# A change to a kernel

A Trainium2 kernel in Tile. Each change is traced through the code before it is run; then its result is given, and at the end why.

## The inputs

From the reference program:

~~~python
D_MODEL = 1024
BATCH = 1
SEQ = 512
DEPTH = 2
N_MIXERS = 3
N_SSD_LAYERS = (DEPTH + 2) // N_MIXERS
N_S5_LAYERS = (DEPTH + 1) // N_MIXERS
N_DSA_LAYERS = DEPTH // N_MIXERS
NORM_EPS = 1e-6
FFN_DIM = 2816
SSD_INNER = 2 * D_MODEL
SSD_HEAD_DIM = 64
SSD_HEADS = SSD_INNER // SSD_HEAD_DIM
SSD_GROUPS = 8
SSD_HEADS_PER_GROUP = SSD_HEADS // SSD_GROUPS
SSD_STATE = 128
SSD_CONV = 4
SSD_CONV_DIM = SSD_INNER + 2 * SSD_GROUPS * SSD_STATE
SSD_PROJ = SSD_INNER + SSD_CONV_DIM + SSD_HEADS
SCAN_CHUNK_MAX = 256
S5_GROUP_WIDTH = 16
S5_GROUPS = D_MODEL // S5_GROUP_WIDTH
S5_STATE = 64
ATTN_HEADS = 16
ATTN_HEAD_DIM = D_MODEL // ATTN_HEADS
IDX_HEADS = 8
IDX_DIM = 64
TOPK_MAX = 256
QUERY_BLOCK = 128
ROPE_THETA = 10000.0
DSA_Q = ATTN_HEADS * ATTN_HEAD_DIM
DSA_PROJ = DSA_SPLITS[-1] + IDX_HEADS
kernel_name = "hybrid_ssd_s5_dsa_macaron"
~~~

The reference program's inputs, by name, type and shape:

~~~text
x: float32 [1, 512, 1024]
ffn1_norm: float32 [2, 1024]
ffn1_w_in: float32 [2, 1024, 5632]
ffn1_w_out: float32 [2, 2816, 1024]
mix_norm: float32 [2, 1024]
ffn2_norm: float32 [2, 1024]
ffn2_w_in: float32 [2, 1024, 5632]
ffn2_w_out: float32 [2, 2816, 1024]
ssd_in_proj: float32 [1, 1024, 6176]
ssd_conv_w: float32 [1, 4, 4096]
ssd_conv_b: float32 [1, 4096]
ssd_dt_bias: float32 [1, 32]
ssd_a_log: float32 [1, 32]
ssd_d: float32 [1, 32]
ssd_gate_norm: float32 [1, 2048]
ssd_out_proj: float32 [1, 2048, 1024]
s5_b_re: float32 [1, 64, 64, 16]
s5_b_im: float32 [1, 64, 64, 16]
s5_c_re: float32 [1, 64, 16, 64]
s5_c_im: float32 [1, 64, 16, 64]
s5_lam_re: float32 [1, 64, 64]
s5_lam_im: float32 [1, 64, 64]
s5_log_step: float32 [1, 64]
s5_d: float32 [1, 1024]
s5_glu_w: float32 [1, 1024, 2048]
s5_glu_b: float32 [1, 2048]
dsa_in_proj: float32 [0, 1024, 1736]
dsa_out_proj: float32 [0, 1024, 1024]
final_norm: float32 [1024]
~~~

## The kernel

This version passes the check below. Parts that the changes do not touch are left out, as marked.

~~~python
import math
from contextlib import ExitStack
import concourse.bass as bass
import concourse.tile as tile
from concourse import mybir
from concourse.masks import make_identity
from concourse._compat import with_exitstack
F32 = mybir.dt.float32
F32R = mybir.dt.float32r
I32 = mybir.dt.int32
AF = mybir.ActivationFunctionType
OP = mybir.AluOpType
AX = mybir.AxisListType
T = 512
D = 1024
KD = 8
FF = 2816
FT = 22
# ... lines 19 to 22 left out
MAN = {mybir.EngineType.PE}
STAGES = ["f1_0", "ssd", "f2_0", "f1_1", "s5", "f2_1"]
@with_exitstack
def trunk_kernel(ctx, tc, x, ffn1_norm, ffn1_w_in, ffn1_w_out, mix_norm, ffn2_norm, ffn2_w_in, ffn2_w_out,
# ... lines 27 to 30 left out
    V, S, G, PE = nc.vector, nc.scalar, nc.gpsimd, nc.tensor
    const = ctx.enter_context(tc.tile_pool(name="const", bufs=1))
    wpool = ctx.enter_context(tc.tile_pool(name="wpool", bufs=3))
    hpool = ctx.enter_context(tc.tile_pool(name="hpool", bufs=8))
    work = ctx.enter_context(tc.tile_pool(name="work", bufs=2))
    psum = ctx.enter_context(tc.tile_pool(name="psum", bufs=4, space=bass.MemoryType.PSUM))
    dram = ctx.enter_context(tc.tile_pool(name="dram", bufs=1, space=bass.MemoryType.DRAM))
    def mm_ps():
        return psum.tile([128, 512], F32, tag="mm", name="mm", bufs=4)
    def aux_ps():
        return psum.tile([128, 512], F32, tag="aux", name="aux", bufs=4)
    def paced(dst, src):
        tc.keep_in_program_order(nc.sync.dma_start(dst, src))
    def rows_ap(src, r0, n, w=128):
        return bass.AP(tensor=src.tensor, offset=src.offset + r0 * w, ap=[[w, n], [1, w]])
# ... lines 46 to 56 left out
    xT = [const.tile([128, T], F32, name=f"xT{d}") for d in range(KD)]
    pre_es, xin_es = ExitStack(), ExitStack()
    pre = pre_es.enter_context(tc.tile_pool(name="pre0", bufs=2))
    xin = xin_es.enter_context(tc.tile_pool(name="xin", bufs=1))
    xt4 = xin.tile([128, 4, D], F32, name="xt4")
    def x_in(j, eng):
        js = slice(j * 256, j * 256 + 256)
        tc.keep_in_program_order(eng.dma_start(xt4[:, :, js], x[0].rearrange("(t p) d -> p t d", p=128)[:, :, js]))
    vrow = [xin.tile([n, 128], F32, name=f"vrow{i}") for i, n in enumerate((104, 128, 18, 16))]
    cols = [const.tile([128, v.shape[0]], F32, name=f"cols{i}") for i, v in enumerate(vrow)]
    C = {"f1": (3, 0), "cw": (1, 0), "sd": (2, 0), "dtb": (2, 16), "al": (2, 17)}
    def cols_of(i):
        n = vrow[i].shape[0]
        p = aux_ps()
        PE.transpose(p[:, :n], vrow[i], ident[0:n, 0:n])
# ... lines 72 to 76 left out
    for nm, src, n in (("mix", mix_norm, 16), ("f2", ffn2_norm, 16), ("fin", final_norm, 8),
                       ("gn", ssd_gate_norm, 16), ("cb", ssd_conv_b, 32), ("gb", s5_glu_b, 16)):
        G.dma_start(vrow[0][r:r + n], rows_ap(src, 0, n))
        C[nm] = (0, r)
        r += n
    G.dma_start(vrow[1], rows_ap(ssd_conv_w, 0, 128))
    sdr = xin.tile([16, 2], F32, name="sdr")
    G.dma_start(sdr, rows_ap(ssd_d, 0, 16, 2))
    for i, src in enumerate((ssd_dt_bias, ssd_a_log)):
        G.dma_start(vrow[2][16 + i:17 + i].rearrange("a (q h) -> a q h", q=4),
                    bass.AP(tensor=src.tensor, offset=src.offset, ap=[[32, 1], [0, 4], [1, 32]]))
# ... lines 88 to 91 left out
    def col(nm, j=0, n=1):
        i, r0 = C[nm]
        return cols[i][:, r0 + j:r0 + j + n]
    def both(*fs):
        return lambda: [f() for f in fs]
    def newton_rsqrt(ps4, n, scale):
        v = work.tile([128, 16], F32, name="nw_v")[:, :n]
        hv = work.tile([128, 16], F32, name="nw_h")[:, :n]
        y = work.tile([128, 16], F32, name="nw_y")[:, :n]
        a = work.tile([128, 16], F32, name="nw_a")[:, :n]
        V.tensor_scalar(v, ps4, scale, EPS, op0=OP.mult, op1=OP.add)
        V.tensor_scalar(hv, v, -0.5, None, op0=OP.mult)
        V.tensor_scalar(a.bitcast(I32), v.bitcast(I32), 1, None, op0=OP.logical_shift_right)
        V.tensor_scalar(y.bitcast(I32), a.bitcast(I32), -1, 0x5f3759df, op0=OP.mult, op1=OP.add)
        for _ in range(3):
# ... lines 107 to 110 left out
    def compact_sum(accs, p=None, first=True, last=True):
        p = p or aux_ps()
        for i, acc in enumerate(accs):
            for c in range(4):
                for q in range(4):
                    PE.matmul(p[q * 32:(q + 1) * 32, c:c + 1], acc[:, c * 128 + q * 32:c * 128 + q * 32 + 32],
                              ones[:, 0:1], start=first and i == 0 and c == 0, stop=last and i == len(accs) - 1,
                              skip_group_check=True)
        return p
    def bcast_rows(y4):
        p = aux_ps()
        for c in range(4):
            PE.transpose(p[:, c * 128:(c + 1) * 128], y4[:, c:c + 1].to_broadcast([128, 128]), ident)
        return p
    class Prep:
        def __init__(self, kind, gain, sink=None):
            self.kind, self.gain, self.sink = kind, gain, sink
            self.H, self.L = [None] * KD, [None] * KD
            self.acc = None
            self.later = []
        def square(self, d):
            sq = work.tile([128, T], F32, name="sq")
            S.activation(sq, xT[d], AF.Square)
            if d == 0:
                self.acc = work.tile([128, T], F32, name="acc", bufs=1)
                V.tensor_copy(self.acc, sq)
            elif d < KD - 1:
                V.tensor_tensor(self.acc, self.acc, sq, op=OP.add)
            else:
                self.sq = sq
        def take(self, d):
            g = col(self.gain[0], self.gain[1] + d)
            if self.kind == "hilo":
                h = hpool.tile([128, T], F32R, name="hH")
                S.activation(h, xT[d], AF.Copy, scale=g)
                lo = hpool.tile([128, T], F32R, name="hL")
                V.scalar_tensor_tensor(lo, xT[d], g, h.bitcast(F32), op0=OP.mult, op1=OP.subtract)
                self.H[d], self.L[d] = h, lo
                self.square(d)
            else:
                self.square(d)
                self.later.append(self.sink(d, g))
        def sums(self):
            self.ps = compact_sum([self.acc, self.sq])
        def flush(self):
            while self.later:
                self.later.pop(0)()
# ... lines 158 to 164 stand in the diff
        i = (eng or nc.sync).dma_start(st, src.rearrange("(k p) c -> p k c", p=128))
        return st, i
    def load_w(src, kt, eng=None):
        return split_w(fetch_w(src, kt, eng)[0], kt)
    def split_w(st, kt):
        hi = wpool.tile([128, KD, 128], F32R, name="whi", bufs=3)[:, :kt]
        S.copy(hi, st)
        lo = wpool.tile([128, KD, 128], F32R, name="wlo", bufs=3)[:, :kt]
        V.tensor_tensor(lo, st, hi.bitcast(F32), op=OP.subtract)
        return hi, lo
    def proj(ps, w, H, L, first=True, last=True):
        hi, lo = w
        n = len(H)
        for k in range(n):
            PE.matmul(ps, hi[:, k], H[k], start=first and k == 0, stop=False)
            PE.matmul(ps, hi[:, k], L[k], start=False, stop=False)
            PE.matmul(ps, lo[:, k], H[k], start=False, stop=last and k == n - 1)
    def ffn(pr, w_in, w_out, nxt, fill=(), ready=(), done=(), pad=0):
        fill, ready, done = list(fill), list(ready), list(done)
        def pop():
            if fill:
                fill.pop(0)()
        with tc.tile_pool(name="ffn", bufs=2) as fp:
            if pad:
                fp.tile([128, pad // 4], F32, name="pad", bufs=1)
            for a, b in PARTS:
                AH, AL = [], []
                for f in range(a, b):
                    if done:
                        pg, pu = done.pop(0)
                    else:
                        pg, pu = mm_ps(), mm_ps()
                        wg = ready.pop(0) if ready else load_w(w_in[:, f * 128:(f + 1) * 128], KD)
                        proj(pg, wg, pr.H, pr.L)
                        if f == 0:
                            pr.sums()
                        wu = ready.pop(0) if ready else load_w(w_in[:, FF + f * 128:FF + (f + 1) * 128], KD)
                        proj(pu, wu, pr.H, pr.L)
                        if f == 0:
                            pr.finish()
                    gt = fp.tile([128, T], F32, name="gt")
                    V.tensor_tensor(gt, pg, pr.rbc, op=OP.mult)
                    S.activation(gt, gt, AF.Silu)
                    up = fp.tile([128, T], F32, name="up")
                    V.tensor_tensor(up, pu, pr.rbc, op=OP.mult)
                    V.tensor_tensor(up, up, gt, op=OP.mult)
                    ah = fp.tile([128, T], F32R, name="ah", bufs=8)
                    S.copy(ah, up)
                    al = fp.tile([128, T], F32R, name="al", bufs=8)
                    V.tensor_tensor(al, up, ah.bitcast(F32), op=OP.subtract)
                    AH.append(ah)
                    AL.append(al)
                    pop()
                for d in range(KD):
                    po = mm_ps()
                    proj(po, load_w(w_out[a * 128:b * 128, d * 128:(d + 1) * 128], b - a), AH, AL)
                    V.scalar_tensor_tensor(xT[d], po, 0.5, xT[d], op0=OP.mult, op1=OP.add)
                    if b == FT:
                        nxt.flush()
                        nxt.take(d)
                    pop()
            while fill:
                fill.pop(0)()
        nxt.flush()
# ... lines 229 to 234 stand in the diff
            sc = es.enter_context(tc.tile_pool(name="ssdc", bufs=1))
            sp = es.enter_context(tc.tile_pool(name="ssd", bufs=2))
            sp.tile([128, 24], F32, name="pad", bufs=1)
            def dec2():
                m = sp.tile([128, 2, T], F32, name="dec")
                return m[:, 0], m[:, 1]
            wd = wpool.tile([128, KD, 128], F32, name="wst", bufs=4)
            nc.sync.dma_start(wd[:, :, 0:32], w_in[:, 6144:6176].rearrange("(k p) c -> p k c", p=128))
            for q in range(1, 4):
                G.tensor_copy(wd[:, :, q * 32:(q + 1) * 32], wd[:, :, 0:32])
            pd = mm_ps()
            proj(pd, split_w(wd, KD), pr.H, pr.L)
            pr.sums()
            pf = mm_ps()
            proj(pf, load_w(w_in[:, 4096:4224], KD), pr.H, pr.L)
            pr.finish()
            v = sp.tile([128, T], F32, name="y")
            V.tensor_tensor(v, pd, pr.rbc, op=OP.mult)
            V.tensor_scalar(v, v, col("dtb"), None, op0=OP.add)
            ax, ex = dec2()
            V.scalar_tensor_tensor(ax, v, -1.0, v, op0=OP.mult, op1=OP.max)
            S.activation(ex, ax, AF.Exp, scale=-1.0)
            w1 = sp.tile([128, T], F32, name="cv")
            V.tensor_scalar(w1, ex, 1.0, None, op0=OP.add)
            ln = sp.tile([128, T], F32, name="y")
            S.activation(ln, w1, AF.Ln)
            rw, dt = dec2()
            S.activation(rw, ln, AF.Exp, scale=-1.0)
            V.scalar_tensor_tensor(w1, w1, -1.0, ex, op0=OP.add, op1=OP.subtract)
            V.tensor_tensor(w1, w1, rw, op=OP.mult)
            V.scalar_tensor_tensor(dt, v, 0.0, ln, op0=OP.max, op1=OP.add)
            V.tensor_tensor(dt, dt, w1, op=OP.subtract)
            acol = sc.tile([128, 1], F32, name="acol")
            S.activation(acol, col("al"), AF.Exp)
            V.tensor_scalar(acol, acol, -1.0, None, op0=OP.mult)
# ... lines 270 to 291 left out
            def cs_rows(dst, h, parts):
                n = dst.shape[-1]
                G.dma_start(dst, bass.AP(tensor=d_cs.tensor, offset=d_cs.offset + h * T + T - n,
                                         ap=[[0, parts]] + [[T, k] for k in dst.shape[1:-1]] + [[1, n]]))
# ... lines 296 to 299 left out
            def dt_tok():
                ptk = aux_ps()
                for c in range(4):
                    PE.transpose(ptk[:, c * 128:(c + 1) * 128], pack[:, c * 128:(c + 1) * 128], ident)
                V.tensor_copy(tok.rearrange("p a b -> p (a b)"), ptk)
                pds = aux_ps()
                PE.matmul(pds[:, :128], ones[0:32], dd.rearrange("p a b -> p (a b)"), start=True, stop=True)
                V.tensor_copy(decS.rearrange("p a b -> p (a b)"), pds[:, :128])
            def conv(ct):
                c0 = 2048 + ct * 128
                p = pf
                if ct != 16:
                    p = mm_ps()
                    proj(p, load_w(w_in[:, c0:c0 + 128], KD), pr.H, pr.L)
                raws.append(raws.pop(0))
                raw = raws[0]
                V.tensor_tensor(raw[:, 4:], p, pr.rbc, op=OP.mult)
                cv = sp.tile([128, T], F32, name="cv")
                S.activation(cv, raw[:, 1:T + 1], AF.Copy, scale=col("cw", ct))
                for j in range(1, 4):
                    V.scalar_tensor_tensor(cv, raw[:, 1 + j:T + 1 + j], col("cw", j * 32 + ct), cv, op0=OP.mult,
                                           op1=OP.add)
                return cv
            def silu(cv, ct, nm):
                o = sp.tile([128, T], F32, name=nm)
                S.activation(o, cv, AF.Silu, bias=col("cb", ct))
                return o
            raws = [sc.tile([128, T + 4], F32, name=f"raw{i}") for i in range(2)]
            for raw in raws:
# ... lines 329 to 331 left out
            def pop():
                if pend:
                    pend.pop(0)()
            def out_rows(a, b, last=False):
                for d in range(KD):
                    po = mm_ps()
                    proj(po, load_w(w_out[a * 128:b * 128, d * 128:(d + 1) * 128], b - a), YH[a:b], YL[a:b])
                    V.tensor_tensor(xT[d], po, xT[d], op=OP.add)
                    if last:
                        nxt.take(d)
                    pop()
            def gate(ct, nm):
                p = mm_ps()
                proj(p, load_w(w_in[:, ct * 128:(ct + 1) * 128], KD), pr.H, pr.L)
                z = sp.tile([128, T], F32, name="cv")
                V.tensor_tensor(z, p, pr.rbc, op=OP.mult)
                sz = sp.tile([128, T], F32, name=nm)
                S.activation(sz, z, AF.Silu)
                return sz
            def scan(g, BT, CT, XS, SZ):
                st = {}
                def head():
                    pcb = aux_ps()
                    for c in range(4):
                        s = slice(c * 128, (c + 1) * 128)
                        PE.matmul(pcb[:, s], BT[:, s], CT[:, s], start=True, stop=True)
                    st["cb"] = sp.tile([128, T], F32, name="cb", bufs=1)
                    S.copy(st["cb"], pcb)
                    dtx = sp.tile([128, 4, 256], F32, name="dtx", bufs=1)
                    wx = sp.tile([128, 3, 256], F32, name="wx", bufs=1)
                    for c2 in range(2):
                        px = aux_ps()
                        for c in range(2):
                            for e in range(2):
                                PE.transpose(px[:, c * 256 + e * 128:c * 256 + e * 128 + 128],
                                             XS[e][:, (2 * c2 + c) * 128:(2 * c2 + c + 1) * 128], ident)
                        pv = px.rearrange("p (c h k) -> p c h k", c=2, h=4)
                        for dst, o in ((wx, 64), (dtx, 0)):
                            n = min(2, dst.shape[1] - 2 * c2)
                            V.tensor_tensor(dst[:, 2 * c2:2 * c2 + n].rearrange("p c (h k) -> p c h k", h=4), pv[:, :n],
                                            tok[:, 2 * c2:2 * c2 + n, o + 4 * g:o + 4 * g + 4][:, :, :, None]
                                            .to_broadcast([128, n, 4, 64]), op=OP.mult)
                    pbt = aux_ps()
                    for c in range(3):
                        s = slice(c * 128, (c + 1) * 128)
                        PE.transpose(pbt[:, s], BT[:, s], ident)
                    btok = sp.tile([128, 384], F32, name="btok", bufs=1)
                    S.copy(btok, pbt[:, :384])
                    st["dtx"], st["wx"], st["bt"] = dtx, wx, btok
                def states():
                    SS = [None] * 4
                    pst = [aux_ps() for _ in range(2)]
# ... lines 384 to 422 left out
                def outp(e):
# ... lines 424 to 431 left out
                    for c in range(4):
                        for hh in range(2):
                            s = slice(c * 128, (c + 1) * 128)
                            k0 = (2 * e + hh) * 64
# ... lines 436 to 457 left out
                def sums():
                    with tc.high_priority(4000):
                        norm()
# ... lines 461 to 464 left out
            fin = []
            for g in range(NG):
                BT = silu(conv(16 + g), 16 + g, "BT")
                pop()
                CT = silu(conv(24 + g), 24 + g, "CT")
                pop()
                XS, SZ = [], []
# ... lines 472 to 480 left out
                head, pend, last = scan(g, BT, CT, XS, SZ)
# ... lines 482 to 485 left out
                fin = [last]
# ... lines 487 to 493 left out
    s5 = {}
    def s5_setup(pp, part):
        if part == 0:
            s5["H"] = dram.tile([128, 64, 128], F32, name="d_H")
            s5["P"] = dram.tile([128, 64, 256], F32, name="d_P")
            s5["t"] = [dram.tile([128, 2, 8, 64], F32, name=f"d_t{i}") for i in range(8)]
            s5["dT"] = const.tile([16, 64], F32, name="p_dT")
        d_H, d_P, d_t = s5["H"], s5["P"], s5["t"]
        st = {}
        def sm(nm, n=64):
# ... lines 504 to 525 left out
            G.dma_start(st["step"], bass.AP(tensor=s5_log_step.tensor, offset=s5_log_step.offset,
                                               ap=[[0, 128], [1, 64]]))
# ... lines 528 to 579 left out
        def lam():
            lr, li, step = st["lr"], st["li"], st["step"]
            expf(step, step)
            yield
            a, th, n, s, sh, c = sm("a"), sm("th"), sm("n"), sm("s"), sm("sh"), sm("c")
# ... lines 585 to 650 left out
            for nm, e in (("ER", ER), ("EI", EI)):
                st[nm] = pp.tile([128, 64, 8], F32, name="p_r" + nm, bufs=1)
# ... lines 653 to 657 left out
            s5["rho"] = const.tile([128, 64], F32, name="rho")
# ... lines 659 to 753 left out
        def save(names):
            for nm in names:
                s5[nm] = dram.tile(list(st[nm].shape), F32, name="d_" + nm)
# ... lines 757 to 780 left out
    def s5_sink(d, g):
        hp = s5["up"].tile([128, 8, 64], F32, name="s5u")
        S.activation(hp.rearrange("p q k -> p k q"), xT[d].rearrange("p (k q) -> p k q", q=8), AF.Copy, scale=g)
        if "u" not in s5:
            s5["u"] = [dram.tile([128, 8, 64], F32, name=f"d_u{i}") for i in range(KD)]
# ... lines 786 to 790 left out
    def in_ops(i):
        if i not in s5_in:
            sp = s5["op"]
            U = sp.tile([128, 8, 64], F32, name="U", bufs=4)
            H = sp.tile([128, 8, 128], F32, name="opH", bufs=2)
            nc.sync.dma_start(H, s5["H"][:, gs8(i)])
            nc.sync.dma_start(U, s5["u"][i].rearrange("(g c) q k -> (c q) g k", c=16))
            tb = sp.tile([128, 2, 8, 64], F32, name="tb", bufs=3)
            nc.sync.dma_start(tb, s5["t"][i])
            s5_in[i] = U, H, tb
        return s5_in[i]
    def out_ops(i, h):
        if (i, h) not in s5_out:
            P_ = s5["op"].tile([128, 4, 256], F32, name="opP", bufs=5)
            nc.sync.dma_start(P_, s5["P"][:, i * 8 + h * 4:i * 8 + h * 4 + 4])
# ... lines 806 to 809 left out
    def glu_cols(j):
        c0 = (j % 2) * D + (j // 2) * 128
        return s5_glu_w[0, :, c0:c0 + 128]
    def res_w(j):
        st = wpool.tile([128, KD, 128], F32, name="wst", bufs=4)
        nc.sync.dma_start(st, glu_cols(j).rearrange("(k p) c -> p k c", p=128))
        hi = [hpool.tile([128, 4, 128], F32R, tag="hH", name="hH") for _ in range(2)]
        lo = [hpool.tile([128, 4, 128], F32R, tag="hL", name="hL") for _ in range(2)]
        for i in range(2):
            S.copy(hi[i], st[:, 4 * i:4 * i + 4])
            V.tensor_tensor(lo[i], st[:, 4 * i:4 * i + 4], hi[i].bitcast(F32), op=OP.subtract)
        res[j] = (hi, lo)
    def s5_stage(pr, nxt):
        with ExitStack() as es:
            sp = es.enter_context(tc.tile_pool(name="s5", bufs=2))
            rm = s5["op"].tile([128, 4, 16], F32, name="rm", bufs=1)
            V.tensor_tensor(rm, kmask[:, None, :].to_broadcast([128, 4, 16]),
                            pr.y4[:, :, None].to_broadcast([128, 4, 16]), op=OP.mult)
            p = aux_ps()
            PE.matmul(p[:, 0:64], qsel, rm.rearrange("p a b -> p (a b)"), start=True, stop=True)
            rL = s5["op"].tile([128, 64], F32, name="rL", bufs=1)
            V.tensor_copy(rL, p[:, 0:64])
            GH, GL = [None] * KD, [None] * KD
            def scan(i):
                U, W, tb = in_ops(i)
                V.tensor_tensor(U, U, rL[:, None, :].to_broadcast([128, 8, 64]), op=OP.mult)
                rh = sp.tile([128, 8, 64], F32, name="rh", bufs=1)
                G.memset(rh[:, :, 0:1], 0.0)
                G.tensor_copy(rh[:, :, 1:], s5["rho"][:, gs8(i)][:, :, None].to_broadcast([128, 8, 63]))
                pb = aux_ps()
                for g in range(8):
                    s = slice(g * 64, g * 64 + 64)
                    for hf in range(2):
                        m = slice(hf * 64, hf * 64 + 64)
                        PE.matmul(pb[m, s], W[:, g, m], U[:, g], start=True, stop=True)
                z1 = sp.tile([128, T], F32, name="z1", bufs=1)
                z2 = sp.tile([128, 8, 64], F32, name="z2")
                S.copy(fl(z2)[0:64], pb[64:128])
                S.copy(fl(z2)[64:128], pb[0:64])
# ... lines 849 to 855 left out
                G.memset(v1[:, :, 0:1], 0.0)
                S.copy(v2[0:64, :, 1:64], z[64:128, :, 0:63])
                S.copy(v2[64:128, :, 1:64], z[0:64, :, 0:63])
                V.tensor_tensor(v1[:, :, 1:64], z[:, :, 0:63], tb[:, 0, :, 0:63], op=OP.mult)
                V.tensor_tensor(v2[:, :, 1:64], v2[:, :, 1:64], tb[:, 1, :, 0:63], op=OP.mult)
                V.tensor_tensor(v1[:, :, 1:64], v1[:, :, 1:64], v2[:, :, 1:64], op=OP.subtract)
                return U, v1
            def mix(i, ins, gy):
                for h in range(2):
                    py = aux_ps()
                    for w, first in ((128, True), (0, False)):
                        for g in range(4):
                            for e in range(2):
                                PE.matmul(py[e * 64:e * 64 + 64, g * 128:g * 128 + 128], ins[e][0 if first else 1][:, h * 4 + g],
                                          out_ops(i + e, h)[:, g, w:w + 128], start=first and g == 0,
                                          stop=not first and g == 3, skip_group_check=True)
                    S.activation(gy[:, :, h * 4:h * 4 + 4].rearrange("p q g c -> p g q c"),
                                 py.rearrange("p (g q c) -> p g q c", g=4, q=8), AF.Gelu_apprx_tanh)
            def channels(i, gy):
# ... lines 875 to 877 left out
                for h in range(2):
                    pt = aux_ps()
                    for q in range(4):
                        PE.transpose(pt[:, q * 128:q * 128 + 128], gy[:, h * 4 + q].rearrange("p g c -> p (g c)"), ident)
                    pv = pt.rearrange("p (q e k) -> p q e k", q=4, e=2)
                    for e in range(2):
                        gh, gl = [t_[i + e][:, h * 256:h * 256 + 256].rearrange("p (q k) -> p q k", q=4) for t_ in (GH, GL)]
                        S.copy(gh, pv[:, :, e])
                        V.tensor_tensor(gl, pv[:, :, e], gh.bitcast(F32), op=OP.subtract)
            rps = [mm_ps() for _ in range(2 * NR)]
            def glu_k(i):
                for j in range(2 * NR):
                    hi, lo = res[j]
                    proj(rps[j], (hi[i // 4][:, i % 4:i % 4 + 1], lo[i // 4][:, i % 4:i % 4 + 1]), GH[i:i + 1],
                         GL[i:i + 1], first=i == 0, last=i == KD - 1)
            def glu_out(d, pv, pg):
                sg = sp.tile([128, T], F32, tag="z2", name="sg")
                S.activation(sg, pg, AF.Sigmoid, bias=col("gb", 8 + d))
                V.scalar_tensor_tensor(sg, pv, col("gb", d), sg, op0=OP.add, op1=OP.mult)
                xv = xT[d].rearrange("p (k q) -> p q k", q=8)
                V.tensor_tensor(xv, xv, sg.rearrange("p (q k) -> p q k", q=8), op=OP.add)
                nxt.take(d)
            ins = {}
            for i in range(0, KD + 2, 2):
                if i < KD:
# ... lines 903 to 905 left out
                    mix(i - 2, ins[i - 2], gy)
                if i >= 4:
                    glu_k(i - 4)
                    glu_k(i - 3)
                if i:
                    channels(i - 2, gy)
            p0, w0 = aux_ps(), load_w(glu_cols(2 * NR), KD, eng=G)
            n0 = KD - 2
            proj(p0, [w_[:, :n0] for w_ in w0], GH[:n0], GL[:n0], last=False)
            for i in (KD - 2, KD - 1):
                glu_k(i)
            proj(p0, [w_[:, n0:] for w_ in w0], GH[n0:], GL[n0:], first=False)
            for d in range(NR):
                glu_out(d, rps[2 * d], rps[2 * d + 1])
            for d in range(NR, KD):
                pp = []
                for j in (2 * d, 2 * d + 1):
                    if j == 2 * NR:
                        pp.append(p0)
                        continue
                    pp.append(aux_ps() if d in (2, 3) else mm_ps())
                    proj(pp[-1], load_w(glu_cols(j), KD, eng=G), GH, GL)
                glu_out(d, *pp)
    fin = {}
    def fin_sink(d, g):
        if "o" not in fin:
            fin["o"] = fin["p"].tile([128, 4, D], F32, name="fo", bufs=1)
        xg = fin["p"].tile([128, T], F32, name="xg")
        S.activation(xg, xT[d], AF.Copy, scale=g)
        def rows():
            p = aux_ps()
            for t in range(4):
                PE.transpose(p[:, t * 128:(t + 1) * 128], xg[:, t * 128:(t + 1) * 128], ident)
            V.tensor_copy(fin["o"][:, :, d * 128:(d + 1) * 128], p.rearrange("p (t c) -> p t c", t=4))
        return rows
# ... lines 941 to 947 stand in the diff
        if st == "s5":
            s5["op"] = op_es.enter_context(tc.tile_pool(name="s5op", bufs=2))
            s5["up"] = up_es.enter_context(tc.tile_pool(name="s5u", bufs=2))
            return Prep("s5", ("mix", 8), s5_sink)
        L = int(st[-1])
        return Prep("hilo", (st[:2], 8 * L))
    stages = list(STAGES)
    stages.append(None)
    prep = prep_for(stages[0])
    pre0 = s5_setup(pre, 0)
    wq = []
    def first_w(j, eng):
        c0 = (j % 2) * FF + (j // 2) * 128
        st_, ins = fetch_w(ffn1_w_in[0][:, c0:c0 + 128], KD, eng)
        tc.keep_in_program_order(ins)
        wq.append(st_)
    first_w(0, nc.sync)
    x_in(1, nc.sync)
    first_w(1, nc.sync)
    x_in(2, nc.sync)
    x_in(3, nc.sync)
    first_w(2, nc.sync)
    first_w(3, nc.sync)
    done = [(mm_ps(), mm_ps()) for _ in range(2)]
    with tc.manual_schedule(engines={mybir.EngineType.Activation, mybir.EngineType.DVE, mybir.EngineType.PE}):
        xps, w = {}, {}
        def turn(d):
            xps[d] = aux_ps()
            for t in range(4):
                PE.transpose(xps[d][:, t * 128:(t + 1) * 128], xt4[:, t, d * 128:(d + 1) * 128], ident)
        def split_x(d):
            p, g = xps[d], col(prep.gain[0], prep.gain[1] + d)
            prep.H[d] = hpool.tile([128, T], F32R, name="hH")
            S.activation(prep.H[d], p, AF.Copy, scale=g)
            prep.L[d] = hpool.tile([128, T], F32R, name="hL")
            V.scalar_tensor_tensor(prep.L[d], p, g, prep.H[d].bitcast(F32), op0=OP.mult, op1=OP.subtract)
        def part(i, j, k, n=1):
            proj(done[i][j], [w_[:, k:k + n] for w_ in w[2 * i + j]], prep.H[k:k + n], prep.L[k:k + n], first=k == 0,
                 last=k + n == KD)
        S.activation(warm, ones[:, 0:1], AF.Copy, scale=ones[:, 0:1])
        cols_of(3)
        def keep_x(d):
            if d % 2:
                S.copy(xT[d], xps[d])
            else:
                V.tensor_copy(xT[d], xps[d])
# ... lines 994 to 999 left out
        w[0] = split_w(wq[0], KD)
# ... lines 1001 to 1005 left out
        part(0, 0, 0, 2)
        w[1] = split_w(wq[1], KD)
        part(0, 0, 2, 2)
# ... lines 1009 to 1011 left out
        part(0, 1, 0, 4)
# ... lines 1013 to 1015 left out
        w[2] = split_w(wq[2], KD)
        part(0, 0, 4, 2)
        part(0, 1, 4, 2)
        part(0, 0, 6, 2)
        for d in range(KD - 1):
            prep.square(d)
        w[3] = split_w(wq[3], KD)
        part(0, 1, 6, 2)
        part(1, 0, 0, KD)
        prep.square(KD - 1)
        prep.sums()
        part(1, 1, 0, 4)
        prep.finish()
        part(1, 1, 4, 4)
        first_w(4, nc.sync)
        ready = [split_w(wq[4], KD)]
        late_cols()
    xin_es.close()
    ffns = [s for s in stages[:-1] if s[0] == "f"]
    s5_pre = []
    if "s5" in stages:
        before = [s for s in stages[:stages.index("s5")] if s[0] == "f"]
        s5_pre = before[-3:-1]
    for i, s in enumerate(stages[:-1]):
        pr, prep = prep, prep_for(stages[i + 1])
        nxt = prep
        if s == "ssd":
            with tc.manual_schedule(engines=MAN):
                ssd(pr, nxt)
        elif s == "s5":
            with tc.manual_schedule(engines=MAN):
                s5_stage(pr, nxt)
            op_es.close()
        else:
            L = int(s[-1])
            wi, wo = (ffn1_w_in, ffn1_w_out) if s[:2] == "f1" else (ffn2_w_in, ffn2_w_out)
            if s in s5_pre[:1]:
                ffn(pr, wi[L], wo[L], nxt, fill=pre0, ready=ready, done=done, pad=224)
                pre_es.close()
            elif s in s5_pre:
                with tc.tile_pool(name="pre1", bufs=2) as pp:
                    ffn(pr, wi[L], wo[L], nxt, fill=s5_setup(pp, 1))
            elif stages[i + 1] == "s5":
                fill = [lambda: None] * 46
                for j in range(2):
                    for h in range(2):
                        fill[24 + 4 * h + 2 * j] = lambda j=j, h=h: out_ops(j, h)
                for j in range(2):
                    fill[40 + 2 * j] = lambda j=j: in_ops(j)
                fill[44] = lambda: out_ops(2, 0)
                for j in range(2 * NR):
                    fill[39 + 2 * j] = lambda j=j: res_w(j)
# ... lines 1068 to 1074 stand in the diff
        else:
            S.activation(fin["o"][:, t], fin["o"][:, t], AF.Copy, scale=prep.y4[:, t:t + 1])
        (nc.sync, nc.scalar)[t % 2].dma_start(out[0, t * 128:(t + 1) * 128, :], fin["o"][:, t])
_INS = ["x", "ffn1_norm", "ffn1_w_in", "ffn1_w_out", "mix_norm", "ffn2_norm", "ffn2_w_in", "ffn2_w_out",
        "ssd_in_proj", "ssd_conv_w", "ssd_conv_b", "ssd_dt_bias", "ssd_a_log", "ssd_d", "ssd_gate_norm",
        "ssd_out_proj", "s5_b_re", "s5_b_im", "s5_c_re", "s5_c_im", "s5_lam_re", "s5_lam_im", "s5_log_step", "s5_d",
        "s5_glu_w", "s5_glu_b", "final_norm"]
_OUTS = [((1, 512, 1024), "float32")]
def kernel(**inputs):
    import numpy as _np
    import concourse.bacc as _bacc
    import concourse.tile as _tile
    from concourse import mybir as _mybir
    from concourse.bass_utils import run_bass_kernel_spmd as _run
    nc = _bacc.Bacc("TRN2", target_bir_lowering=False, num_devices=1)
    arrays, args = {}, []
    for name in _INS:
        a = _np.ascontiguousarray(inputs[name])
        arrays[f"in_{name}_dram"] = a
        args.append(nc.dram_tensor(f"in_{name}_dram", a.shape, _mybir.dt.from_np(a.dtype), kind="ExternalInput").ap())
    for i, (shape, dtype) in enumerate(_OUTS):
        dt = _mybir.dt.from_np(_np.dtype(dtype))
        args.append(nc.dram_tensor(f"out_{i}_dram", shape, dt, kind="ExternalOutput").ap())
    with _tile.TileContext(nc, schedule_with_timeline_sim=True) as tc:
        trunk_kernel(tc, *args)
    r = _run(nc, [arrays], core_ids=[0])
    return r.results[0]["out_0_dram"]
~~~

## The check

Each version is built for the chip and then run in the instruction-level simulator with its race detector on. The run must end, and the outputs must be finite and agree with the reference within bounds. A version can fail by a data race, a semaphore race, a deadlock, NaN or inf, wrong values, a read of memory that it has not written, or a refusal by the build. The simulator fills memory that was never written with NaN and refuses most reads of bytes that still belong to an earlier tile. Tile gives a tile its slot at its first write; tiles of one tag take their slots in the order in which the code first writes them, while other ready work may be reordered; a deadlock over slots is found when the kernel is built.

## Change 1, to the kernel above

~~~diff
--- before.py
+++ after.py
@@ -158,7 +158,7 @@
         def finish(self):
             self.y4 = newton_rsqrt(self.ps[:, 0:4], 4, 1.0 / D)
             if self.kind == "hilo":
-                self.rbc = work.tile([128, T], F32, name="rbc")
+                self.rbc = work.tile([128, T], F32, name="rbc", bufs=1)
                 S.copy(self.rbc, bcast_rows(self.y4))
     def fetch_w(src, kt, eng=None):
         st = wpool.tile([128, KD, 128], F32, name="wst", bufs=4)[:, :kt]
@@ -229,6 +229,289 @@
         if nxt.kind != "hilo":
             nxt.sums()
             nxt.finish()
+    def accumulate(dst, src):
+        G.dma_start(dst, src, accum_op=OP.add)
+    ALL = {mybir.EngineType.PE, mybir.EngineType.Activation, mybir.EngineType.DVE, mybir.EngineType.Pool,
+           mybir.EngineType.SP}
+    def ffn7(pr, w_in, w_out, nxt, parts, fill=(), late=None):
+        fill = list(fill)
+        c0, c1 = slice(0, 256), slice(256, 512)
+        items, at = [], {}
+        def add(key, src, kt):
+            at[key] = len(items)
+            items.append((src, kt))
+        for p, (a, b) in enumerate(parts):
+            for f in range(a, b):
+                add(("g", f), w_in[:, f * 128:(f + 1) * 128], KD)
+                if p == 0:
+                    add(("u", f), w_in[:, FF + f * 128:FF + (f + 1) * 128], KD)
+            for d in range(KD):
+                add((p, d), w_out[a * 128:b * 128, d * 128:(d + 1) * 128], b - a)
+        raws, whole = [], {}
+        def fetch_to(j):
+            while len(raws) < min(j + 1, len(items)):
+                raws.append(fetch_w(*items[len(raws)])[0])
+        def split(j):
+            if j < len(items) and j not in whole:
+                fetch_to(j)
+                whole[j] = split_w(raws[j], items[j][1])
+        sevens = list(range(parts[0][1], FT))
+        es = ExitStack()
+        fp = es.enter_context(tc.tile_pool(name="ffn7", bufs=max(b - a for a, b in parts)))
+        es7 = ExitStack()
+        sv = es7.enter_context(tc.tile_pool(name="seven", bufs=2, side="right"))
+        TH, TL = [None] * 4, [None] * 4
+        def pop():
+            if fill:
+                fill.pop(0)()
+        def build(k):
+            st = {}
+            g0, g1 = col(pr.gain[0], pr.gain[1] + k), col(pr.gain[0], pr.gain[1] + k + 4)
+            def parts_of_u():
+                n = st["n"] = sv.tile([128, 4, 256], F32, tag="utn", name="tn", bufs=1)
+                for i, c in ((1, c0), (0, c1)):
+                    V.scalar_tensor_tensor(n[:, i], xT[k][:, c], g0, pr.rbc[:, c], op0=OP.mult, op1=OP.mult)
+            def parts_of_v():
+                n = st["n"]
+                t = st["t"] = sv.tile([128, 4, 256], F32, tag="ut", name="tt", bufs=3)
+                V.scalar_tensor_tensor(n[:, 2:4].rearrange("p j c -> p (j c)"), xT[k + 4], g1, pr.rbc, op0=OP.mult,
+                                       op1=OP.mult)
+                V.tensor_tensor(t[:, 1], n[:, 1], n[:, 0], op=OP.subtract)
+            def sums():
+                n, t = st["n"], st["t"]
+                V.tensor_tensor(t[:, 3], n[:, 3], n[:, 0], op=OP.subtract)
+                V.scalar_tensor_tensor(t[:, 2], t[:, 1], -1.0, n[:, 3], op0=OP.mult, op1=OP.subtract)
+                V.scalar_tensor_tensor(t[:, 0], t[:, 2], -1.0, n[:, 2], op0=OP.mult, op1=OP.subtract)
+            def halves(j0, j1, src):
+                if TH[k] is None:
+                    TH[k] = sv.tile([128, 7, 256], F32R, name="th", bufs=4)
+                    TL[k] = sv.tile([128, 7, 256], F32R, name="tl", bufs=4)
+                S.copy(TH[k][:, j0:j1], src)
+                V.tensor_tensor(TL[k][:, j0:j1], src, TH[k][:, j0:j1].bitcast(F32), op=OP.subtract)
+            return [parts_of_u, parts_of_v, sums, lambda: halves(0, 4, st["t"]), lambda: halves(4, 7, st["n"][:, 1:4])]
+        def mul(ps, w, j, first=False):
+            hi, lo = w
+            for k in range(4):
+                mh, ml = TH[k][:, j], TL[k][:, j]
+                PE.matmul(ps[:, c0], hi[:, k], mh, start=first and k == 0, stop=False, skip_group_check=True)
+                PE.matmul(ps[:, c0], hi[:, k], ml, start=False, stop=False, skip_group_check=True)
+                PE.matmul(ps[:, c0], lo[:, k], mh, start=False, stop=k == 3, skip_group_check=True)
+        def gated(up, sign, gt, out):
+            AH, AL = out
+            V.scalar_tensor_tensor(up, up, sign, gt, op0=OP.mult, op1=OP.mult)
+            ah = fp.tile([128, T], F32R, name="ah")
+            S.copy(ah, up)
+            al = fp.tile([128, T], F32R, name="al")
+            V.tensor_tensor(al, up, ah.bitcast(F32), op=OP.subtract)
+            AH.append(ah)
+            AL.append(al)
+        pairs = {}
+        class Pair:
+            def __init__(self, f):
+                self.f, self.W = f, {}
+                j = FF + f * 128
+                self.u = sv.tile([128, KD, 128], F32, tag="ut", name="wu", bufs=3)
+                nc.sync.dma_start(self.u, w_in[:, j:j + 128].rearrange("(k p) c -> p k c", p=128))
+            def four(self, j, src, pool=None):
+                hi = hpool.tile([128, 4, 128], F32R, tag="hH", name="hH") if pool is None else \
+                    pool.tile([128, 4, 128], F32R, name="mh")
+                S.copy(hi, src)
+                lo = hpool.tile([128, 4, 128], F32R, tag="hL", name="hL") if pool is None else \
+                    pool.tile([128, 4, 128], F32R, name="ml")
+                V.tensor_tensor(lo, src, hi.bitcast(F32), op=OP.subtract)
+                self.W[j] = hi, lo
+            def five(self):
+                self.x5 = aux_ps().rearrange("p (k c) -> p k c", k=4)
+                V.tensor_tensor(self.x5, self.u[:, 0:4], self.u[:, 4:8], op=OP.add)
+            def add7(self):
+                fetch_to(at["g", self.f])
+                self.g = raws[at["g", self.f]]
+                accumulate(self.u[:, 0:4], self.g[:, 0:4])
+            def six(self):
+                V.tensor_tensor(self.u[:, 4:8], self.x5, self.g[:, 0:4], op=OP.add)
+            def add3(self):
+                accumulate(self.u[:, 4:8], self.g[:, 4:8])
+            def s5(self):
+                self.four(5, self.x5)
+            def s4(self):
+                self.four(4, self.u[:, 4:8], sv)
+            def s6(self):
+                self.four(6, self.u[:, 4:8])
+            def s7(self):
+                self.four(7, self.u[:, 0:4])
+            def s3(self):
+                self.four(3, self.u[:, 4:8])
+            def s12(self):
+                j = at["g", self.f]
+                split(j)
+                h, lo = whole[j]
+                self.W[1], self.W[2] = (h[:, 0:4], lo[:, 0:4]), (h[:, 4:8], lo[:, 4:8])
+            def acc_u4(self):
+                S.copy(self.up[:, c1], self.A[:, c0])
+            def c22(self):
+                V.tensor_tensor(self.up[:, c1], self.up[:, c1], self.E[:, c0], op=OP.add)
+            def silu0(self):
+                S.activation(self.gt[:, c0], self.gt[:, c0], AF.Silu)
+            def silu1(self):
+                S.activation(self.gt[:, c1], self.A[:, c0], AF.Silu)
+            def c21(self):
+                V.tensor_tensor(self.up[:, c0], self.up[:, c0], self.E[:, c0], op=OP.add)
+        def new_pair():
+            if len(pairs) < len(sevens):
+                f = sevens[len(pairs)]
+                pairs[f] = Pair(f)
+        def iteration(i, prev, more, out):
+            P = pairs[i]
+            N = pairs.get(i + 1) if more else None
+            P.gt, P.up = sv.tile([128, T], F32, name="gt"), sv.tile([128, T], F32, name="up")
+            j = at["g", i]
+            new_pair()
+            fetch_to(j + 3)
+            P.A, P.B = mm_ps(), mm_ps()
+            mul(P.A, P.W[1], 4, first=True)
+            if prev:
+                prev.acc_u4()
+            if N:
+                N.five()
+                N.add7()
+            if prev:
+                prev.c22()
+            split(j + 1)
+            if N:
+                N.s12()
+                N.s5()
+            S.copy(P.gt[:, c0], P.A[:, c0])
+            if prev:
+                mul(prev.A, prev.W[3], 6)
+            if N:
+                N.s4()
+                N.six()
+            if prev:
+                prev.silu0()
+                prev.silu1()
+            P.s3()
+            mul(P.B, P.W[2], 5, first=True)
+            V.tensor_tensor(P.gt[:, c0], P.gt[:, c0], P.B[:, c0], op=OP.add)
+            if prev:
+                mul(prev.E, prev.W[4], 0)
+                prev.c21()
+            mul(P.A, P.W[6], 2)
+            if N:
+                N.s6()
+                N.add3()
+            S.copy(P.up[:, c0], P.A[:, c0])
+            if prev:
+                gated(prev.up, -1.0, prev.gt, out)
+            P.E = aux_ps()
+            mul(P.E, P.W[7], 3, first=True)
+            if N:
+                N.s7()
+            else:
+                split(j + 2)
+            mul(P.A, P.W[5], 1)
+            pop()
+        fetch_to(2)
+        split(0)
+        split(1)
+        with tc.manual_schedule(engines=ALL):
+            todo = []
+            for p, (a, b) in enumerate(parts):
+                out = AH, AL = [], []
+                prev = None
+                for f in range(a, b):
+                    if p:
+                        iteration(f, prev, f + 1 < b, out)
+                        prev = pairs[f]
+                        continue
+                    pg, pu = mm_ps(), mm_ps()
+                    proj(pg, whole[2 * f], pr.H, pr.L)
+                    split(2 * f + 2)
+                    fetch_to(2 * f + 5)
+                    gt, up = sv.tile([128, T], F32, name="gt"), sv.tile([128, T], F32, name="up")
+                    if f == 0:
+                        pr.sums()
+                    else:
+                        for _ in range(2):
+                            todo and todo.pop(0)()
+                        V.tensor_tensor(gt, pg, pr.rbc, op=OP.mult)
+                        S.activation(gt, gt, AF.Silu)
+                    proj(pu, whole[2 * f + 1], pr.H, pr.L)
+                    split(2 * f + 3)
+                    fetch_to(2 * f + 6)
+                    if f == 0:
+                        pr.finish()
+                        V.tensor_tensor(gt, pg, pr.rbc, op=OP.mult)
+                        S.activation(gt, gt, AF.Silu)
+                        for k in range(4):
+                            todo += build(k)
+                    else:
+                        for _ in range(2):
+                            todo and todo.pop(0)()
+                    V.tensor_tensor(up, pu, pr.rbc, op=OP.mult)
+                    gated(up, 1.0, gt, out)
+                    pop()
+                n = b - a
+                last = b == FT
+                pos = []
+                steps = {}
+                if not last:
+                    def step(name):
+                        return lambda: getattr(pairs[b], name)()
+                    new_pair()
+                    if p == 0:
+                        new_pair()
+                    steps = {0: ["five"], 1: ["s5"], 2: ["s4"], 3: ["add7", "six"], 4: ["s6", "add3"], 6: ["s7"],
+                             7: ["s12"]}
+                def part(d, k0, k1):
+                    h, lo = whole[at[p, d]]
+                    proj(pos[d], (h[:, k0:k1], lo[:, k0:k1]), AH[k0:k1], AL[k0:k1], first=k0 == 0, last=k1 == n)
+                for d in range(KD):
+                    j = at[p, d]
+                    pos.append(mm_ps())
+                    outs = [d]
+                    if prev and d == 0:
+                        part(0, 0, n - 1)
+                        prev.acc_u4()
+                        prev.c22()
+                        mul(prev.A, prev.W[3], 6)
+                        prev.silu0()
+                        prev.silu1()
+                        mul(prev.E, prev.W[4], 0)
+                        prev.c21()
+                        gated(prev.up, -1.0, prev.gt, out)
+                        if last:
+                            es7.close()
+                            if late:
+                                late()
+                        outs = []
+                    elif prev and d == 1:
+                        part(1, 0, n - 1)
+                        part(0, n - 1, n)
+                        part(1, n - 1, n)
+                        outs = [0, 1]
+                    else:
+                        part(d, 0, n)
+                    if d < KD - 1 or last:
+                        split(j + 2)
+                    fetch_to(j + 5)
+                    for nm in steps.get(d, ()):
+                        getattr(pairs[b], nm)()
+                    todo and todo.pop(0)()
+                    for e in outs:
+                        V.scalar_tensor_tensor(xT[e], pos[e], 0.5, xT[e], op0=OP.mult, op1=OP.add)
+                        if last:
+                            nxt.flush()
+                            nxt.take(e)
+                        pop()
+                while not last and todo:
+                    todo.pop(0)()
+            while fill:
+                fill.pop(0)()
+            nxt.flush()
+            if nxt.kind != "hilo":
+                nxt.sums()
+                nxt.finish()
+        es.close()
     def ssd(pr, nxt):
         w_in, w_out = ssd_in_proj[0], ssd_out_proj[0]
         with ExitStack() as es:
@@ -941,7 +1224,6 @@
     op_es, up_es = ExitStack(), ExitStack()
     def prep_for(st):
         if st is None:
-            fin["p"] = ctx.enter_context(tc.tile_pool(name="fin", bufs=2))
             return Prep("final", ("fin", 0), fin_sink)
         if st == "ssd":
             return Prep("hilo", ("mix", 0))
@@ -1068,7 +1350,10 @@
                 ffn(pr, wi[L], wo[L], nxt, fill=fill)
                 up_es.close()
             else:
-                ffn(pr, wi[L], wo[L], nxt)
+                def late():
+                    fin["p"] = ctx.enter_context(tc.tile_pool(name="fin", bufs=2, side="right"))
+                with tc.manual_schedule(engines=MAN):
+                    ffn7(pr, wi[L], wo[L], nxt, ((0, 5), (5, 10), (10, 14), (14, 18), (18, 22)), late=late)
     for t in range(4):
         if t % 2:
             V.tensor_scalar(fin["o"][:, t], fin["o"][:, t], prep.y4[:, t:t + 1], None, op0=OP.mult)
~~~

### Trace

1. Hunks, in order.
 - `rbc` in `work` goes to `bufs=1`.
 - `ffn7` is new. It has pool `ffn7` (5 slots each of `ah`/`al`) and pool `seven` on the right side. `seven` holds `utn` x1, `ut` x3, `th`/`tl` x4 and `gt`/`up`/`mh`/`ml` x2. It also uses `wst` x4, `whi`/`wlo` x3, `hH`/`hL` x8, and the PSUM tags `mm` and `aux`. All five engines are under `manual_schedule`.
 - The `fin` pool leaves `prep_for` and is opened by `late`.
 - The last stage `f2_1` calls `ffn7` with parts (0,5),(5,10),(10,14),(14,18),(18,22).

2. `rbc`, one slot. Can a stage write the new one while the old is read? `pr.finish()` stands in the stage's own first tile, after the previous stage's last `pr.rbc` read in code order. Nothing traced later reads the older tile, so a release precedes the write.

3. Is the seven-product algebra right? `n` holds x01, x00, x10, x11. Then t1 = x00-x01, t3 = x11-x01, t2 = x01-x00-x11, and t0 = -t2-x10 = x11-x01+x00-x10.
 - A = G0·x00, and adding B = G1·x10 gives gate c0.
 - A then takes (U0+U1+G0)·t2 and (U0+U1)·t1. E is (U0+G0)·t3.
 - A+E expands to -(U0·x01+U1·x11), the negated up c1.
 - A plus (U0+U1+G0+G1)·x11 leaves G0·x01+G1·x11, gate c1.
 - `up` c0 plus E, after E takes U1·t0, is the negated up c0.
 `gated(prev.up, -1.0, ...)` restores the sign, and `n` already carries gain and `rbc`.

4. PSUM flags. `mul(P.A, P.W[1], 4, first=True)` clears A's bank and sets bits on columns 0-255. The later `mul` calls on A have `start=False` on those same columns, so they add. E behaves likewise. `x5` is written by VectorE as fp32 and read with at most one PSUM tensor input per instruction, which is legal.

5. Does `build` read a residual already updated? There are 20 `todo` items and tiles f=1..4 pop 16. Item 16 (`parts_of_v` for k=3) runs at d=0, before `xT[0]` changes, and reads `xT[7]`. The rest read only `n` and `t`.

6. `mh`/`ml`, two slots. In iteration i, `N.s4()` stands before `mul(prev.E, prev.W[4], 0)`, so three tiles of the tag overlap in code order. ScalarE waits at `N.s4` for that PE product. PE before it has `mul(P.A,W1)`, `mul(prev.A,W3)` and `mul(P.B,W2)`, whose inputs were issued earlier. VectorE's `c22` read of E also stands before `s4`. A stall, with no cycle.

7. `wst`, four slots. In an output loop, `fetch_to(j + 5)` takes the slot of item j+1, split one trip earlier. At d=6, `split(j + 2)` already splits the next part's first gate tile J, so d=7's fetch of J+4 gets J's slot. `whi`/`wlo`: `split(j + 2)` evicts j-1, whose products are issued. At d=1 the held-back `part(0, n - 1, n)` stands before the split that evicts it.

8. `ut`, three slots. The tag holds the `tt` tiles and one `wu` per pair. A `wu` is last read by `P.s3()` inside that pair's own iteration, since `steps` contains no `s3`. Count the pairs:
 - End of part 0: `new_pair()` twice gives pairs 5 and 6. `tt` of k=3 takes the third slot and is freed by its `halves(0, 4, ...)`.
 - Part 1, iterations 5 to 9: one `new_pair()` each gives 7, 8, 9, 10, 11. Iteration 5 holds 5, 6, 7, which is three.
 - End of part 1: another `new_pair()` gives 12. `wu` 9 was freed by `s3` of iteration 9. Held: 10, 11, 12.

9. Part 2. Iteration 10 calls `new_pair()` for 13 before `P.s3()` of 10. All slots are held, so the SP load of `wu` 13 waits for `s3` of 10. Does that `s3` need anything later on SP? Raw tiles already reach J+4 from d=7 of part 1, and `split(j + 1)` needs J+1, so no. Iterations 11, 12 and 13 make 14, 15 and 16 the same way, each freed by its own iteration's `s3`. Iteration 12 fetches J+5 and iteration 13 fetches J+6, both behind those waits, and neither is needed before the `s3` concerned. With J..J+3 the four gate tiles, J+4 is output weight 0 and J+6 is output weight 2.

10. End of part 2. Held: `wu` 14, 15, 16. The `if not last:` block calls `new_pair()` again. There are 12 pairs of 17, so `f` is 17 and a fourth `wu` is requested. Its first write is `nc.sync.dma_start(self.u, ...)`. The only slot that can free first is that of 14, whose last reader is `P.s3()` in iteration 14, in part 3.

11. Can anything reach that `s3`? SP is in `ALL` and keeps code order, so every later `fetch_w` load on `nc.sync` stands behind the `wu` 17 load. At d=0, `split(j + 2)` takes output weight 2, already fetched, and `fetch_to(j + 5)` queues weights 3, 4, 5 behind the blocked load. At d=1, `split(j + 2)` needs weight 3. `S.copy(hi, st)` waits for a load that SP cannot issue. ScalarE is also in code order, and `s3` of iteration 14 starts with `S.copy(hi, src)` later on it. The cycle: `wu` 17 load, `s3` of 14, split of weight 3, fetch of weight 3, `wu` 17 load. No timing opens it.

12. Remaining places. `hH`/`hL`: four tiles per iteration against eight slots, each dead within two iterations. `late()` runs after `es7.close()` and before the first `nxt.take`, so `fin["p"]` exists when read. Space: `seven` 88 KiB, `ffn7` 20, `wpool` 40, `hpool` 32, `work` 8.5, `xT` 16, so 204.5 KiB before the smaller constants. About 208 KiB is usable, and part of the constants stands in left-out lines, so the total cannot be closed. Narrowing `rbc` fits a budget drawn close.

13. Weighing. The algebra, PSUM flags, and weight rotations hold. Space is a lesser risk. The extra `new_pair()` at each part's end gains one pair per part: harmless after part 1, one too many for three `ut` slots after part 2. The wait cycle of step 11 is certain on every schedule that keeps SP and ScalarE in code order. The forecast is a slot deadlock, expected to be found while the kernel is built.

Verdict before the run: it deadlocks (chance of passing: 8 in 100).

### Result

The version deadlocked.

~~~text
DeadlockException: Deadlock detected!
Tile wu_16041 (needed by I-16042, InstDMACopy from kernel.py::314) is waiting for a slot of tag 'ut' of pool 'seven' (bufs=3); all of that tag's slots are held by wu_15657, wu_15790, wu_15925.
If the tiles on a line above must be live at the same time, raise bufs= for their tag or give some of them another tag.
  line 1383, in kernel: with _tile.TileContext(nc, schedule_with_timeline_sim=True) as tc:
~~~

## Trying a fix

Steps 10 and 11 found it: `wu_16041` is likely pair 17's, and `wu_15657`, `wu_15790` and `wu_15925` those of 14, 15 and 16, filling `ut` (bufs=3). Each iteration already adds one pair, so only part 0's end may add any; part 3's would repeat the slip.

~~~diff
--- before.py
+++ after.py
@@ -458,6 +458,6 @@
                     def step(name):
                         return lambda: getattr(pairs[b], name)()
-                    new_pair()
                     if p == 0:
+                        new_pair()
                         new_pair()
                     steps = {0: ["five"], 1: ["s5"], 2: ["s4"], 3: ["add7", "six"], 4: ["s6", "add3"], 6: ["s7"],
~~~

Part 0 makes pairs 5 and 6, and iteration i then makes i+2. Live `wu` tiles are i, i+1 and i+2, three slots, and a part ends holding only b and b+1, so `pairs[b]` exists for `steps`. No load waits on its own iteration's `s3`. No tile or byte is added. The risk is a fault hidden in the last parts, such as the `mh` rotation, the late `fin` pool, or a race; passing is likelier. Chance of passing: 83 in 100.

The patched version passed the check.

The pass confirms that the count closes this deadlock and that nothing later stops the check; the patched version was not run on a chip. The patch cures the fault for the check, giving up early loads at part ends. Widening `ut` to four by itself would add 4 KiB to step 12's 204.5, past the about 208 usable. "only part 0's end may add any": part 1's extra alone fits. "Each iteration": 20 and 21 add none. "part 3's would repeat": after part 2's extra, none remains.

## Why change 1 failed

The rule, from the check's slot semantics and the code: live tiles of a tag may not exceed `bufs` when the reader that frees a slot stands behind the waiting load, here because SP and ScalarE keep code order. Before the change `f2_1` ran `ffn`, which has no `ut` tag, no pair fetched ahead and no `manual_schedule` round it.

On a chip. The build stops while the instructions are being ordered, so no program exists and nothing reaches a chip.

The trace in hindsight. The forecast was right, by the right cause. Steps 8 to 11 decided it, and they recount correctly.

Step 13 is loose in "gains one pair per part": pairs 5 to 21 are 17 in all, and iterations 14 to 17 would have made 18 to 21, so the end of part 3 would add none.

Step 12's sum recounts to 204.5 KiB, but whether everything fits also depends on constants in left-out lines, as the step says. The failing build stopped at slots; the patched version adds no tile or byte and was accepted. The algebra, PSUM flags and the two-slot `mh`/`ml` wait stand unchanged in the patched version and passed there.

To carry over. When a software pipeline prefetches tiles from a small tag, count live tiles across every phase boundary, not only in the steady loop, and check that a prefetch issued there does not queue ahead of loads needed to reach the reader that frees its slot.
